# A change to a kernel

A Trainium2 kernel in raw Bass. Each change is traced through the code before it is run; then its result is given, and at the end why.

## The inputs

From the reference program:

~~~python
D_MODEL = 1024
BATCH = 1
SEQ = 2048
DEPTH = 1
GRID_W = 64
CTX_LEN = 256
N_MIXERS = 3
N_ATTN_LAYERS = len(range(0, DEPTH, N_MIXERS))
N_LRU_LAYERS = len(range(1, DEPTH, N_MIXERS))
N_CONV_LAYERS = len(range(2, DEPTH, N_MIXERS))
HEAD_DIM = 64
N_HEADS = D_MODEL // HEAD_DIM
N_KV_HEADS = 4
GROUP = N_HEADS // N_KV_HEADS
WINDOW = 128
BLOCK = 128
ROPE_BASE = 10000.0
D_RNN = D_MODEL
LRU_BLOCK_W = 256
N_LRU_BLOCKS = D_RNN // LRU_BLOCK_W
LRU_CONV_W = 4
LRU_CONV_PAD = (LRU_CONV_W // 2, LRU_CONV_W - 1 - LRU_CONV_W // 2)
LRU_C = 8.0
CONV_K = 31
CONV_PAD = (CONV_K // 2, CONV_K // 2)
N_EXPERTS = 16
D_FF_EXPERT = 2 * D_MODEL
EC_CAPACITY_FACTOR = 2
DEEPNORM_ALPHA = (2 * DEPTH) ** 0.25
DEEPNORM_BETA = (8 * DEPTH) ** -0.25
LN_EPS = 1e-5
NEG_INF = -1e30
kernel_name = "hybrid_interleaved_diffusion_trunk"
~~~

The reference program's inputs, by name, type and shape:

~~~text
x: float32 [1, 2048, 1024]
c: float32 [1, 1024]
ctx: float32 [1, 256, 1024]
c_ctx: float32 [1024]
ada_w: float32 [1, 1024, 6144]
ada_b: float32 [1, 6144]
ln1_g: float32 [1, 1024]
ln1_b: float32 [1, 1024]
ln2_g: float32 [1, 1024]
ln2_b: float32 [1, 1024]
attn_w_qkv: float32 [1, 1024, 1536]
attn_sink: float32 [1, 16]
attn_w_o: float32 [1, 1024, 1024]
lru_w_in: float32 [0, 1024, 2048]
lru_conv_w: float32 [0, 4, 1024]
lru_conv_b: float32 [0, 1024]
lru_gate_a_w: float32 [0, 2, 4, 256, 256]
lru_gate_a_b: float32 [0, 2, 1024]
lru_gate_x_w: float32 [0, 2, 4, 256, 256]
lru_gate_x_b: float32 [0, 2, 1024]
lru_lambda: float32 [0, 2, 1024]
lru_w_out: float32 [0, 1024, 1024]
conv_w_in: float32 [0, 1024, 2048]
conv_b_in: float32 [0, 2048]
conv_dw_w: float32 [0, 31, 1024]
conv_dw_b: float32 [0, 1024]
conv_ln_g: float32 [0, 1024]
conv_ln_b: float32 [0, 1024]
conv_w_out: float32 [0, 1024, 1024]
conv_b_out: float32 [0, 1024]
moe_router: float32 [1, 1024, 16]
moe_w1: float32 [1, 16, 1024, 2048]
moe_w3: float32 [1, 16, 1024, 2048]
moe_w2: float32 [1, 16, 2048, 1024]
~~~

## The kernel

This version passes the check below. Parts that the changes do not touch are left out, as marked.

~~~python
from contextlib import ExitStack
import concourse.bass as bass
from concourse import mybir
F32 = mybir.dt.float32
F32R = mybir.dt.float32r
BF16 = mybir.dt.bfloat16
F16 = mybir.dt.float16
U32 = mybir.dt.uint32
I32 = mybir.dt.int32
ALU = mybir.AluOpType
ACT = mybir.ActivationFunctionType
AX_X = mybir.AxisListType.X
P = 128
BANK = 512
# ... lines 15 to 17 left out
        _, self.T, self.D = x.shape
        self.CTX = ctx.shape[1]
        self.H = attn_sink.shape[1]
        self.DH = self.D // self.H
        self.QKV = attn_w_qkv.shape[2]
        self.G = (self.QKV // self.DH - self.H) // 2
        self.HG = self.H // self.G
        self.E = moe_router.shape[2]
        self.F = moe_w1.shape[3]
        self.CAP = 2 * self.T // self.E
        self.NT = self.T // P
        self.NC = self.CTX // P
        self.KD = self.D // P
        self.MOD = ada_w.shape[2]
        self.WIN = 3 * P
# ... lines 33 to 36 left out
def wait(eng, sem, value):
    if isinstance(value, int) and value <= 0:
        return
    eng.wait_ge(sem, value)
# ... lines 41 to 49 left out
def modulation(nc, d, io, scratch, const, wqkv_hi, wqkv_lo):
    RING = 3
# ... lines 52 to 54 left out
    with ExitStack() as ctx:
        sb = lambda n, s, t=F32: ctx.enter_context(nc.sbuf_tensor(n, s, t))
        sem = lambda n: ctx.enter_context(nc.semaphore(n))
# ... lines 58 to 60 left out
        bias = [sb(f"bias{q}", [2, BANK]) for q in range(RING)]
        mod = [sb(f"mod{q}", [2, BANK]) for q in range(RING)]
        w_raw = sb("w_raw", [P, d.KD, BANK])
        ps = [ctx.enter_context(nc.psum_tensor(f"mod_ps{q}", [P, BANK], F32)) for q in range(RING)]
# ... lines 65 to 129 left out
def projection(nc, d, io, scratch, const, wqkv_hi, wqkv_lo, k_ctx, v_ctx):
# ... lines 131 to 133 left out
    HALF = d.DH // 2
    FILL = 4
    NB = 3
    def fills_before(s):
        return 2 * s if isinstance(s, int) and s <= S0 else 2 * S0 + 6 * (s - S0)
    with ExitStack() as ctx:
        sb = lambda n, s, t=F32: ctx.enter_context(nc.sbuf_tensor(n, s, t))
        psum = lambda n, s: ctx.enter_context(nc.psum_tensor(n, s, F32))
        sem = lambda n: ctx.enter_context(nc.semaphore(n))
        rows = sb("mod_rows", [P, 4, d.D])
        x_in = [sb(f"x_in{b}", [P, d.D]) for b in range(2)]
# ... lines 145 to 158 left out
        ps_t = [psum(f"ps_t{b}", [P, FILL, P]) for b in range(NB)]
        rows_loaded, rows_ready, tables_loaded = sem("rows_loaded"), sem("rows_ready"), sem("tables_loaded")
        x_loaded = [sem(f"x_loaded{b}") for b in range(2)]
# ... lines 162 to 165 left out
        turned, moved = sem("turned"), sem("moved")
# ... lines 167 to 169 left out
        def run(eng, step, ahead=0):
# ... lines 171 to 188 left out
        def _(sp):
# ... lines 190 to 199 left out
            def load(s, b):
                wait(sp, modulated, s - 1)
                src = io["x"][0, bass.ds((s - S0) * P, P), :] if is_latent(s) else io["ctx"][0, s * P:(s + 1) * P, :]
# ... lines 203 to 249 left out
        def _(act):
            def step(s, b):
                if in_range(s):
                    act.wait_ge(x_turned, s + 1)
                    wait(act, projected, s - 1)
                    act.activation(u_hi[b][:], ps_x[:], ACT.Copy).then_inc(u_hi_done, 1)
                t = s - 1
                if in_range(t):
# ... lines 258 to 262 left out
                    else:
                        v_hi = v_ctx[:, t, :, 0:d.DH]
                    act.activation(v_hi, ps_q[:, ROT:d.QKV].rearrange("p (g n) -> p g n", g=d.G),
                                   ACT.Copy).then_inc(v_hi_done, 1)
                t = s - 2
                if in_range(t):
                    if is_latent(t):
                        wait(act, k_stored, 16 * (t - S0))
                        wait(act, q_stored, 16 * (t - S0))
                        act.wait_ge(pads_stored, 64)
                    for f, (is_q, h) in enumerate(fill_plan(t)):
                        bank = ps_t[bank_of(t, f)]
                        act.wait_ge(turned, fills_before(t) + f + 1)
                        if is_q:
                            dst, src = qt_out[:, h:h + FILL, :], bank[:]
# ... lines 278 to 284 stand in the diff
                    wait(act, turned, fills_before(t))
                    if is_latent(t):
                        act.activation(q_split[:, :, 0, :], rot_a[:, 0:d.H, :], ACT.Copy)
                    act.activation(k_split[:, :, 0, :, :], copies(rot_a[:, d.H:HK, :], 2, 2),
                                   ACT.Copy).then_inc(hi_done, 1)
            run(act, step)
        @block.vector
        def _(dve):
            dve.memset(qt_out[:, 0:2 * d.G, :], 0.0).then_inc(zeroed, 1)
            dve.wait_ge(rows_loaded, 64)
            dve.tensor_scalar(rows[:, 0:4:2, :], rows[:, 0:4:2, :], 1.0, None, ALU.add).then_inc(rows_ready, 1)
            dve.wait_ge(tables_loaded, 32)
            def step(s, b):
                if in_range(s):
                    dve.wait_ge(u_hi_done, s + 1)
                    wait(dve, projected, s - 1)
                    dve.tensor_tensor(u_lo[b][:], ps_x[:], u_hi[b][:].bitcast(F32), ALU.subtract).then_inc(u_lo_done, 1)
                t = s - 1
                if in_range(t):
# ... lines 304 to 306 left out
                    heads = ps_q[:, 0:ROT].rearrange("p (h n) -> p h n", n=d.DH)
                    if is_latent(t):
                        wait(dve, added, t)
                        cs = cos[:, bass.ds(t - S0, 1), :].broadcast_to([P, HK, d.DH])
                        dve.tensor_tensor(rot_a[:], heads, cs, ALU.mult)
                        for to, of in ((0, 1), (1, 0)):
                            sn = sin[:, bass.ds(t - S0, 1), to * HALF:(to + 1) * HALF].broadcast_to([P, HK, HALF])
                            last = dve.tensor_tensor(rot_b[:, :, to * HALF:(to + 1) * HALF],
# ... lines 315 to 335 left out
        def _(pe):
            def step(s, b):
                if in_range(s):
                    pe.wait_ge(modulated, s + 1)
                    wait(pe, u_lo_done, s)
                    for k in range(d.KD):
                        last = pe.transpose(ps_x[:, k, :], x_mod[b][:, k * P:(k + 1) * P], const["ident"][:])
                    last.then_inc(x_turned, 1)
                t = s - 1
                if in_range(t):
# ... lines 346 to 350 left out
                    for n in range(0 if is_latent(t) else 2, 3):
                        cols = slice(n * BANK, (n + 1) * BANK)
                        for k in range(d.KD):
                            for i, (u, w) in enumerate(((u_hi, wqkv_hi), (u_hi, wqkv_lo), (u_lo, wqkv_hi))):
                                last = pe.matmul(ps_q[:, cols], u[c][:, k, :], w[:, k, cols],
                                                 start=(k == 0 and i == 0), stop=(k == d.KD - 1 and i == 2))
                    last.then_inc(projected, 1)
                t = s - 2
                if in_range(t):
                    pe.wait_ge(hi_done, t + 1)
                    pe.wait_ge(lo_done, t + 1)
                    for f, (is_q, h) in enumerate(fill_plan(t)):
                        bank = ps_t[bank_of(t, f)]
                        wait(pe, moved, fills_before(t) + f + 1 - NB)
                        for i in range(FILL):
                            src = q_split[:, h + i, :, :] if is_q else k_split[:, h + i // 2, i % 2, :, :]
                            last = pe.transpose(bank[:, i, :], src.rearrange("p a n -> p (a n)").bitcast(F32),
                                                const["ident"][:])
                        last.then_inc(turned, 1)
            run(pe, step)
def attention(nc, d, io, scratch, const, k_ctx, v_ctx, aff):
    SLOT = 2 * BANK
    W0, W1, C1 = BANK - d.WIN, BANK, BANK + d.CTX
# ... lines 374 to 380 stand in the diff
        psum = lambda n, s: ctx.enter_context(nc.psum_tensor(n, s, F32))
        sem = lambda n: ctx.enter_context(nc.semaphore(n))
# ... lines 383 to 393 stand in the diff
        o_sum = sb("o_sum", [P, HP, P])
        o_hi = sb("o_hi", [P, HP, P], F32R)
        o_lo = sb("o_lo", [P, HP, P], F32R)
        z = sb("z", [P, d.D])
        t_out = sb("t_out", [P, d.D])
        r_out = sb("r_out", [P, d.D])
        tt = sb("tt", [P, d.KD, P])
        row_g1 = sb("row_g1", [P, d.D])
        row_tg = sb("row_tg", [P, d.D])
        row_tb = sb("row_tb", [P, d.D])
        row_rg = sb("row_rg", [P, d.D])
        row_rb = sb("row_rb", [P, d.D])
# ... lines 406 to 419 stand in the diff
        minus_half = sb("minus_half", [P, 1])
        rstd = sb("rstd", [P, 1])
        lg_t = sb("lg_t", [d.E, P])
        lg_max = sb("lg_max", [P, 1])
        lg_exp = sb("lg_exp", [P, d.E])
        lg_sum = sb("lg_sum", [P, 1])
        lg_inv = sb("lg_inv", [P, 1])
        ps_s = [psum(f"ps_s{b}", [P, SLOT]) for b in range(2)]
        ps_t = [psum(f"ps_pt{b}", [P, HG, P]) for b in range(2)]
        ps_o = psum("ps_o", [P, HG, P])
        ps_y = psum("ps_y", [P, BANK])
        rows_loaded, rows_mid, rows_ready = sem("rows_loaded"), sem("rows_mid"), sem("rows_ready")
# ... lines 432 to 443 stand in the diff
        mv_done, var_done, rstd_done, n_done = sem("mv_done"), sem("var_done"), sem("rstd_done"), sem("n_done")
        scaled, t_done, r_done = sem("scaled3"), sem("t_done"), sem("r_done")
        t_stored, r_stored, aff_stored = sem("t_stored"), sem("r_stored"), sem("aff_stored")
        tt_turned, tt_moved, lg_summed, lg_moved, lg_turned = (sem("tt_turned"), sem("tt_moved"), sem("lg_summed"),
                                                               sem("lg_moved"), sem("lg_turned"))
# ... lines 449 to 466 stand in the diff
            for row, src in ((row_g1, mod[0:1, 2 * d.D:3 * d.D]), (row_tg, io["ln1_g"]), (row_tb, io["ln1_b"]),
                             (row_rg, mod[0:1, 4 * d.D:5 * d.D]), (row_rb, mod[0:1, 3 * d.D:4 * d.D])):
                sp.dma_start(row[:], src.broadcast_to([P, d.D])).then_inc(rows_loaded, 16)
            sp.dma_start(sink[:], io["attn_sink"].broadcast_to([P, d.H])).then_inc(rows_loaded, 16)
# ... lines 471 to 507 stand in the diff
        @block.gpsimd
        def _(pool):
# ... lines 510 to 515 stand in the diff
            pool.affine_select(out=mask[:, 1, :], in_=mask[:, 1, :], compare_op=ALU.is_ge, fill=NEG, base=0,
                               pattern=[[-1, P]], channel_multiplier=1).then_inc(masks_made, 1)
# ... lines 518 to 542 stand in the diff
                        pool.tensor_tensor(r_out[:], r_out[:], row_rb[:], ALU.add).then_inc(r_done, 1)
            run(pool, body)
        @block.scalar
        def _(act):
            for n in range(4):
                cols = slice(n * BANK // 2, (n + 1) * BANK // 2)
                wait(act, wo_hi_done, n)
                wait(act, wo_lo_done, n)
                act.dma_start(wo_raw[:], io["attn_w_o"][0].rearrange("(k p) n -> p k n", p=P)[:, :, cols]).then_inc(wo_loaded, 16)
                act.wait_ge(wo_loaded, 16 * (n + 1))
                act.activation(wo_hi[:, :, cols], wo_raw[:], ACT.Copy).then_inc(wo_hi_done, 1)
# ... lines 554 to 584 stand in the diff
                        act.activation(o_low[:], ps_o[d.DH:P], ACT.Copy).then_inc(o_copied, 1)
                        if pg == G - 1:
# ... lines 587 to 608 stand in the diff
            dve.wait_ge(rows_mid, 3)
            dve.tensor_tensor(row_tg[:], row_tg[:], row_rg[:], ALU.mult).then_inc(rows_mid, 1)
            dve.tensor_tensor(row_tb[:], row_tb[:], row_rg[:], ALU.mult).then_inc(rows_mid, 1)
            dve.wait_ge(rows_mid, 5)
            dve.tensor_tensor(row_tb[:], row_tb[:], row_rb[:], ALU.add).then_inc(rows_mid, 1)
            dve.wait_ge(rows_mid, 6)
            dve.tensor_copy(row_rg[:], z[:]).then_inc(rows_mid, 1)
            dve.tensor_copy(row_rb[:], t_out[:]).then_inc(rows_mid, 1)
            dve.wait_ge(rows_mid, 8)
            dve.sem_inc(rows_ready, 1)
            for n in range(4):
                cols = slice(n * BANK // 2, (n + 1) * BANK // 2)
                dve.wait_ge(wo_hi_done, n + 1)
                dve.tensor_tensor(wo_lo[:, :, cols], wo_raw[:], wo_hi[:, :, cols].bitcast(F32),
                                  ALU.subtract).then_inc(wo_lo_done, 1)
# ... lines 624 to 650 stand in the diff
                dve.wait_ge(pt_hi_done, m + 1)
                wait(dve, pv_done, m - 1)
                dve.tensor_tensor(pt_lo[b][:], ps_t[b][:], pt_hi[b][:].bitcast(F32), ALU.subtract).then_inc(pt_lo_done, 1)
            def join(i, g):
                m = 4 * i + g
                dve.wait_ge(o_copied, m + 1)
                if g == 0:
                    wait(dve, o_lo_done, i)
                for odd in range(2):
                    last = dve.tensor_tensor(o_sum[odd * d.DH:(odd + 1) * d.DH, 2 * g:2 * g + 2, :],
                                             ps_o[0:d.DH, odd:HG:2, :], o_low[:, odd:HG:2, :], ALU.add)
                last.then_inc(o_added, 1)
                if g == G - 1:
# ... lines 664 to 676 stand in the diff
                                         op0=ALU.mult, op1=ALU.add).then_inc(z_done, 1)
                dve.wait_ge(z_done, n + 1)
                dve.bn_stats(stats[:, half, :], z[:, cols]).then_inc(stats_done, 1)
                if half == 1:
                    dve.wait_ge(stats_done, n + 1)
                    apart(dve, const["carried"])
                    dve.bn_aggr(mean_var[:], stats[:].rearrange("p a b -> p (a b)")).then_inc(mv_done, 1)
                    dve.wait_ge(mv_done, t + 1)
# ... lines 685 to 737 stand in the diff
                b = (KB * g + j) % 2
                if j == 0:
# ... lines 740 to 754 stand in the diff
                pe.matmul(ps_o[:], v, pt_lo[b][:], start=False, stop=(j == KB - 1)).then_inc(pv_done, 1)
            def output(t, half):
                cols = slice(half * BANK, (half + 1) * BANK)
# ... lines 758 to 803 stand in the diff
    NE = d.NT * d.E
    with ExitStack() as ctx:
        sb = lambda n, s, t=F32: ctx.enter_context(nc.sbuf_tensor(n, s, t))
        psum = lambda n, s: ctx.enter_context(nc.psum_tensor(n, s, F32))
        sem = lambda n: ctx.enter_context(nc.semaphore(n))
        ones = sb("ones_bf", [P, P], BF16)
        upto = sb("upto_bf", [P, P], BF16)
        bit = sb("bit", [P, 1], I32)
        best = sb("best", [P, d.E])
        cand = sb("cand", [P, d.E])
        kept = sb("kept", [P, d.E])
        reach = sb("reach", [P, d.NT, d.E], BF16)
        count = sb("count", [P, d.E], BF16)
        above = sb("above", [P, d.NT, d.E], BF16)
        equal = sb("equal", [P, d.NT, d.E], BF16)
        missing = sb("missing", [P, d.E])
        early = sb("early", [P, d.NT, d.E])
        chosen = sb("chosen", [P, d.NT, d.E], BF16)
# ... lines 822 to 824 left out
        tried, compared, counted, summed, judged, raised, halved = (sem("tried"), sem("compared"), sem("counted"),
# ... lines 826 to 883 left out
        def _(pe):
            def rank(of):
                flat = of[:].rearrange("p t e -> p (t e)")
                for back in range(d.NT):
                    last = pe.matmul(ps_r[:, back * d.E:NE], (ones if back else upto)[:], flat[:, 0:NE - back * d.E],
# ... lines 889 to 903 left out
def experts(nc, d, io, scratch, const, slot_of):
    KH = 4
    RAW, RING = 3, 3
# ... lines 907 to 912 left out
    TB = 3
# ... lines 914 to 924 left out
    with ExitStack() as ctx:
        sb = lambda n, s, t=F32: ctx.enter_context(nc.sbuf_tensor(n, s, t))
        psum = lambda n, s: ctx.enter_context(nc.psum_tensor(n, s, F32))
        sem = lambda n: ctx.enter_context(nc.semaphore(n))
# ... lines 929 to 949 left out
        ps_t = [psum(f"ps_et{b}", [P, 2, d.CAP]) for b in range(TB)]
# ... lines 951 to 957 left out
        turned, hi_done, lo_done = sem("e_turned"), sem("e_hi_done"), sem("e_lo_done")
# ... lines 959 to 1127 left out
            def turn(e, f, source):
                n = FILLS * e + f + d.KD // 2
                bank = ps_t[(f + d.KD // 2) % TB]
                wait(pe, lo_done, n - TB + 1)
                for k in range(2):
                    for s in range(NS):
                        last = pe.transpose(bank[:, k, s * P:(s + 1) * P], source(s, k), const["ident"][:])
                return last.then_inc(turned, 1)
# ... lines 1136 to 1185 left out
def final_norm(nc, d, io, scratch, const, out):
    NG = 4
    TG = d.NT // NG
    with ExitStack() as ctx:
        sb = lambda n, s, t=F32: ctx.enter_context(nc.sbuf_tensor(n, s, t))
        sem = lambda n: ctx.enter_context(nc.semaphore(n))
# ... lines 1192 to 1195 left out
        mean_var = [sb(f"mean_var6_{b}", [P, 2]) for b in range(2)]
        var_eps = sb("var_eps6", [P, d.NT])
        rstd = sb("rstd6", [P, d.NT])
        shift = sb("shift6", [P, d.NT])
# ... lines 1200 to 1202 left out
        stats_done, mv_done, var_done, rstd_done, shift_done = (sem("stats_done6"), sem("mv_done6"), sem("var_done6"),
                                                                sem("rstd_done6"), sem("shift_done6"))
        norm_done, gain_done, out_done, stored = sem("norm_done6"), sem("gain_done6"), sem("out_done6"), sem("stored6")
        block = ctx.enter_context(nc.Block())
        def run(eng, step, before=None):
# ... lines 1208 to 1265 left out
def trunk(nc, io, out, stop_after=9):
    d = Dims(*[io[k] for k in ("x", "ctx", "ada_w", "attn_w_qkv", "attn_sink", "moe_router", "moe_w1")])
    scratch = {
        "mod": nc.dram_tensor("mod_scr", (2, d.MOD), F32).ap(),
        "qt": nc.dram_tensor("qt_scr", (d.NT, P, d.H, P), F32).ap(),
        "kt": nc.dram_tensor("kt_scr", (P, d.G, 2, (d.NT + 2) * P), F32).ap(),
        "tok": nc.dram_tensor("tok_scr", (d.T, d.D + d.E), F32).ap(),
        "res": nc.dram_tensor("res_scr", (d.T, d.D), F32).ap(),
# ... lines 1274 to 1276 left out
        sb = lambda n, s, t=F32: ctx.enter_context(nc.sbuf_tensor(n, s, t))
        const = {"ident": sb("ident", [P, P]), "ident_bf": sb("ident_bf", [P, P], BF16),
                 "carried": ctx.enter_context(nc.semaphore("carried"))}
        k_ctx = sb("k_ctx", [P, d.G, 2, d.CTX], F32R)
        v_ctx = sb("v_ctx", [P, d.NC, d.G, 2 * d.DH], F32R)
# ... lines 1282 to 1311 left out
    inv = (np.float32(base) ** (-np.arange(head_dim // 4, dtype=np.float32) / np.float32(head_dim // 4))).astype(np.float32)
# ... lines 1313 to 1325 left out
    io = {name: nc.dram_tensor(f"in_{name}", a.shape, mybir.dt.from_np(a.dtype), kind="ExternalInput").ap()
          for name, a in arrays.items()}
# ... lines 1328 to 1331 left out
~~~

## The check

Each version is built for the chip and then run in the instruction-level simulator with its race detector on. The run must end, and the outputs must be finite and agree with the reference within bounds. A version can fail by a data race, a semaphore race, a deadlock, NaN or inf, wrong values, a read of memory that it has not written, or a refusal by the build. The simulator fills memory that was never written with NaN and refuses most reads of bytes that still belong to an earlier tile.

## Change 1, to the kernel above

~~~diff
--- before.py
+++ after.py
@@ -278,7 +278,7 @@
                         else:
                             src = bank[:].rearrange("p (g s) n -> p g s n", s=2)
                             dst = kt_out[:, h:h + 2] if is_latent(t) else k_ctx[:, h:h + 2, :, t * P:(t + 1) * P]
-                        act.activation(dst, src, ACT.Copy).then_inc(moved, 1)
+                        act.activation(dst, src, ACT.Copy, scale=d.DH ** -0.5 if is_q else 1.0).then_inc(moved, 1)
                 t = s - 1
                 if in_range(t):
                     act.wait_ge(added, t + 1)
@@ -374,7 +374,7 @@
     KEYS = d.WIN + d.CTX
     KB = KEYS // P
     HG, G, NT = d.HG, d.G, d.NT
-    SCALE = d.DH ** -0.5
+    LG = BANK // 2
     HP = d.H // 2
     with ExitStack() as ctx:
         sb = lambda n, s, t=F32: ctx.enter_context(nc.sbuf_tensor(n, s, t))
@@ -383,11 +383,11 @@
         wo_raw = sb("wo_raw", [P, HP, BANK // 2])
         wo_hi = sb("wo_hi", [P, HP, d.D], F32R)
         wo_lo = sb("wo_lo", [P, HP, d.D], F32R)
-        q_in = [sb(f"q_in{g}", [P, HG, P], F32R) for g in range(G)]
-        k_in = [sb(f"k_in{g}", [P, 2, d.WIN], F32R) for g in range(G)]
-        v_in = [sb(f"v_in{g}", [P, 3, 2 * d.DH], F32R) for g in range(G)]
+        q_in = [sb(f"q_in{b}", [P, HG, P], F32R) for b in range(2)]
+        k_in = [sb(f"k_in{b}", [P, 2, d.WIN], F32R) for b in range(2)]
+        v_in = [sb(f"v_in{b}", [P, 3, 2 * d.DH], F32R) for b in range(2)]
         x_in = sb("xa_in", [P, d.D])
-        prob = [sb(f"prob{b}", [P, HG, KEYS]) for b in range(2)]
+        prob = [sb(f"prob{g}", [P, HG, KEYS + 1]) for g in range(G)]
         pt_hi = [sb(f"pt_hi{b}", [P, HG, P], F32R) for b in range(2)]
         pt_lo = [sb(f"pt_lo{b}", [P, HG, P], F32R) for b in range(2)]
         o_low = sb("o_low", [d.DH, HG, P])
@@ -406,14 +406,12 @@
         router = sb("router", [P, d.KD, d.E])
         mask = sb("mask", [P, 3, P], BF16)
         sink = sb("sink", [P, d.H])
-        neg_sink = sb("neg_sink", [P, d.H])
-        neg_max = sb("neg_max", [P, HG])
-        bias = [sb(f"bias_{b}", [P, HG]) for b in range(2)]
-        total = [sb(f"total{b}", [P, HG]) for b in range(2)]
-        sink_in = sb("sink_in", [P, HG])
-        sink_exp = sb("sink_exp", [P, HG])
-        all_sum = sb("all_sum", [P, HG])
-        inv = [sb(f"inv{b}", [P, HG]) for b in range(2)]
+        sink_part = [sb(f"sink_part{n}", [P, d.H], BF16) for n in range(3)]
+        sink_key = sb("sink_key", [P, d.H], BF16)
+        ones = sb("ones3", [P, P], BF16)
+        neg_max = [sb(f"neg_max{b}", [P, HG]) for b in range(2)]
+        total = [sb(f"total{g}", [P, HG]) for g in range(G)]
+        inv = [sb(f"inv{g}", [P, HG]) for g in range(G)]
         stats = sb("stats", [P, 2, 6])
         mean_var = sb("mean_var", [P, 2])
         var_eps = sb("var_eps", [P, 1])
@@ -432,12 +430,11 @@
         masks_made, sink_ready, half_made = sem("masks_made"), sem("sink_ready"), sem("half_made")
         router_loaded = sem("router_loaded")
         wo_loaded, wo_hi_done, wo_lo_done = sem("wo_loaded"), sem("wo_hi_done"), sem("wo_lo_done")
-        qk_loaded = [sem(f"qk_loaded{g}") for g in range(G)]
-        v_loaded = [sem(f"v_loaded{g}") for g in range(G)]
+        qk_loaded = [sem(f"qk_loaded{b}") for b in range(2)]
+        v_loaded = [sem(f"v_loaded{b}") for b in range(2)]
         x_loaded = sem("xa_loaded")
-        scored, maxed, biased, expd = sem("scored"), sem("maxed"), sem("biased"), sem("expd")
-        sink_added, sink_expd, summed, inverted, normed = (sem("sink_added"), sem("sink_expd"), sem("summed"),
-                                                           sem("inverted"), sem("normed"))
+        scored, maxed, expd = sem("scored"), sem("maxed"), sem("expd")
+        inverted, normed = sem("inverted"), sem("normed")
         turned, pt_hi_done, pt_lo_done, pv_done = sem("p_turned"), sem("pt_hi_done"), sem("pt_lo_done"), sem("pv_done")
         o_copied, o_added, o_hi_done, o_lo_done = sem("o_copied"), sem("o_added"), sem("o_hi_done"), sem("o_lo_done")
         y_summed, y_gated, z_done, stats_done = sem("y_summed"), sem("y_gated"), sem("z_done"), sem("stats_done")
@@ -449,18 +446,19 @@
         lg_maxed, lg_expd, lg_inverted, aff_done = sem("lg_maxed"), sem("lg_expd"), sem("lg_inverted"), sem("aff_done")
         block = ctx.enter_context(nc.Block())
         def run(eng, body, ahead=0):
-            for i in range(2):
+            for i in range(3):
                 body(i)
-            with eng.Fori(2, NT - 1) as i:
+            with eng.Fori(3, NT - 1) as i:
                 body(i)
-            for i in range(NT - 1, NT + 2):
+            for i in range(NT - 1, NT + 3):
                 body(i)
         def tile(i):
             return not isinstance(i, int) or 0 <= i < NT
-        def slot(g, h):
-            return (4 * g + h + (2 if g else 0)) % 2
-        def back(i, g):
-            return (i, g - 1) if g else (i - 1, G - 1)
+        ORDER = (("S", 0), ("T", 0), ("S", 1), ("T", 1), ("P", 0), ("T", 2), ("P", 1), ("S", 2), ("T", 3),
+                 ("P", 2), ("T", 4), ("P", 3), ("S", 3), ("P", 4))
+        ORDER_ACT = (("T", 0), ("S", 0), ("T", 1), ("S", 1), ("T", 2), ("T", 3), ("S", 2), ("T", 4), ("S", 3))
+        def shift(i, g, steps):
+            return i + (g + steps) // G, (g + steps) % G
         @block.sync
         def _(sp):
             mod = scratch["mod"]
@@ -471,37 +469,41 @@
             sp.dma_start(router[:], io["moe_router"][0].rearrange("(k p) e -> p k e", p=P)).then_inc(router_loaded, 16)
             def load_qk(i, g):
                 qt = scratch["qt"][bass.ds(i, 1), :, g * HG:(g + 1) * HG, :].rearrange("t p h n -> p (t h) n")
-                sp.dma_start(q_in[g][:].bitcast(F32), qt).then_inc(qk_loaded[g], 16)
-                sp.dma_start(k_in[g][:].bitcast(F32), scratch["kt"][:, g, :, bass.ds(i * P, d.WIN)]).then_inc(qk_loaded[g], 16)
+                sp.dma_start(q_in[g % 2][:].bitcast(F32), qt).then_inc(qk_loaded[g % 2], 16)
+                sp.dma_start(k_in[g % 2][:].bitcast(F32),
+                             scratch["kt"][:, g, :, bass.ds(i * P, d.WIN)]).then_inc(qk_loaded[g % 2], 16)
             def load_v(i, g):
-                sp.dma_start(v_in[g][:].bitcast(F32), scratch["v"][bass.ds(i, 3), :, g, :]
-                             .rearrange("t p n -> p t n")).then_inc(v_loaded[g], 16)
-            for g in range(G):
+                sp.dma_start(v_in[g % 2][:].bitcast(F32), scratch["v"][bass.ds(i, 3), :, g, :]
+                             .rearrange("t p n -> p t n")).then_inc(v_loaded[g % 2], 16)
+            for g in range(2):
                 load_qk(0, g)
                 load_v(0, g)
             def body(i):
                 for g in range(G):
-                    if tile(i + 1) and tile(i):
+                    ni, ng = shift(i, g, 2)
+                    if tile(i) and tile(ni):
                         sp.wait_ge(scored, 16 * i + HG * (g + 1))
-                        load_qk(i + 1, g)
-                    pi, pg = back(i, g)
-                    if tile(pi) and tile(pi + 1):
+                        load_qk(ni, ng)
+                    pi, pg = shift(i, g, -2)
+                    if tile(pi) and tile(i):
                         sp.wait_ge(pv_done, KB * (4 * pi + pg + 1))
-                        load_v(pi + 1, pg)
-                    if g == 1 and tile(i - 2):
-                        t = i - 2
+                        load_v(i, g)
+                    t = i - 1
+                    if g == 1 and tile(t):
+                        wait(sp, z_done, 2 * t)
+                        sp.dma_start(x_in[:], io["x"][0, bass.ds(t * P, P), :]).then_inc(x_loaded, 16)
+                    t = i - 2
+                    if g == 2 and tile(t):
+                        sp.wait_ge(t_done, t + 1)
+                        sp.dma_start(scratch["tok"][bass.ds(t * P, P), 0:d.D], t_out[:]).then_inc(t_stored, 16)
+                    if g == 3 and tile(t):
+                        sp.wait_ge(r_done, t + 1)
+                        sp.dma_start(scratch["res"][bass.ds(t * P, P), :], r_out[:]).then_inc(r_stored, 16)
+                    t = i - 3
+                    if g == 2 and tile(t):
                         sp.wait_ge(aff_done, t + 1)
                         sp.dma_start(scratch["tok"][bass.ds(t * P, P), d.D:d.D + d.E],
                                      aff[:, bass.ds(t, 1), :].rearrange("p t e -> p (t e)")).then_inc(aff_stored, 16)
-                    if g == 0 and tile(i - 2):
-                        t = i - 2
-                        sp.wait_ge(t_done, t + 1)
-                        sp.dma_start(scratch["tok"][bass.ds(t * P, P), 0:d.D], t_out[:]).then_inc(t_stored, 16)
-                        sp.wait_ge(r_done, t + 1)
-                        sp.dma_start(scratch["res"][bass.ds(t * P, P), :], r_out[:]).then_inc(r_stored, 16)
-                    if g == 3 and tile(i):
-                        wait(sp, z_done, 2 * i)
-                        sp.dma_start(x_in[:], io["x"][0, bass.ds(i * P, P), :]).then_inc(x_loaded, 16)
             run(sp, body)
             for s in (t_stored, r_stored, aff_stored):
                 sp.wait_ge(s, 16 * NT)
@@ -510,6 +512,7 @@
             pool.memset(minus_half[:], -0.5).then_inc(half_made, 1)
             pool.memset(mask[:, 0:2, :], 0.0).then_inc(masks_made, 1)
             pool.memset(mask[:, 2, :], NEG).then_inc(masks_made, 1)
+            pool.memset(ones[:], 1.0).then_inc(masks_made, 1)
             pool.wait_ge(masks_made, 1)
             pool.affine_select(out=mask[:, 0, :], in_=mask[:, 0, :], compare_op=ALU.is_ge, fill=NEG, base=0,
                                pattern=[[1, P]], channel_multiplier=-1).then_inc(masks_made, 1)
@@ -518,25 +521,27 @@
             pool.wait_ge(rows_ready, 1)
             def body(i):
                 for g in range(G):
-                    if tile(i):
-                        pool.wait_ge(inverted, 4 * i + g + 1)
+                    pi, pg = shift(i, g, -1)
+                    if tile(pi):
+                        pool.wait_ge(inverted, 4 * pi + pg + 1)
                         apart(pool, const["carried"])
                         for h in range(HG):
-                            last = pool.tensor_scalar(prob[g % 2][:, h, :], prob[g % 2][:, h, :],
-                                                      inv[g % 2][:, h:h + 1], 1.0, ALU.mult, ALU.mult)
+                            last = pool.tensor_scalar(prob[pg][:, h, :], prob[pg][:, h, :],
+                                                      inv[pg][:, h:h + 1], 1.0, ALU.mult, ALU.mult)
                         last.then_inc(normed, 1)
-                    t = i - 1
-                    if tile(t) and g == 2:
+                    t = i - 2
+                    if g == 0 and tile(t):
                         pool.wait_ge(var_done, t + 1)
                         pool.wait_ge(half_made, 1)
                         pool.tensor_tensor(rstd[:], var_eps[:], minus_half[:], ALU.pow).then_inc(rstd_done, 1)
-                    if tile(t) and g == 3:
+                    if g == 1 and tile(t):
                         pool.wait_ge(n_done, t + 1)
                         wait(pool, t_stored, 16 * t)
-                        wait(pool, tt_turned, t)
+                        wait(pool, tt_turned, 2 * t)
                         pool.tensor_tensor(t_out[:], z[:], row_tg[:], ALU.mult).then_inc(scaled, 1)
                         pool.wait_ge(scaled, 2 * t + 1)
                         pool.tensor_tensor(t_out[:], t_out[:], row_tb[:], ALU.add).then_inc(t_done, 1)
+                    if g == 2 and tile(t):
                         wait(pool, r_stored, 16 * t)
                         pool.tensor_tensor(r_out[:], z[:], row_rg[:], ALU.mult).then_inc(scaled, 1)
                         pool.wait_ge(scaled, 2 * t + 2)
@@ -554,31 +559,41 @@
             def exp(i, g, h):
                 n = 16 * i + HG * g + h
                 if h == 0:
-                    wait(act, turned, KB * (4 * i + g - 1))
-                act.wait_ge(biased, n + 1)
-                act.activation(prob[g % 2][:, h, :], ps_s[slot(g, h)][:, W0:C1], ACT.Exp, scale=SCALE,
-                               bias=bias[g % 2][:, h:h + 1], accum_out=total[g % 2][:, h:h + 1]).then_inc(expd, 1)
-                if h == HG - 1:
-                    act.wait_ge(sink_added, 4 * i + g + 1)
-                    act.activation(sink_exp[:], sink_in[:], ACT.Exp).then_inc(sink_expd, 1)
+                    wait(act, turned, KB * (4 * (i - 1) + g + 1))
+                act.wait_ge(maxed, n + 1)
+                act.activation(prob[g][:, h, :], ps_s[h % 2][:, W0:C1 + 1], ACT.Exp,
+                               bias=neg_max[g % 2][:, h:h + 1], accum_out=total[g][:, h:h + 1]).then_inc(expd, 1)
             def part(i, g, j):
                 m = KB * (4 * i + g) + j
                 b = (KB * g + j) % 2
                 act.wait_ge(turned, m + 1)
                 wait(act, pv_done, m - 1)
                 act.activation(pt_hi[b][:], ps_t[b][:], ACT.Copy).then_inc(pt_hi_done, 1)
+            def move_tt(t, half):
+                act.wait_ge(tt_turned, 2 * t + half + 1)
+                if half == 0:
+                    wait(act, lg_summed, t)
+                act.activation(tt[:, 4 * half:4 * half + 4, :], ps_y[:].rearrange("p (k n) -> p k n", n=P),
+                               ACT.Copy).then_inc(tt_moved, 1)
             def body(i):
                 for g in range(G):
-                    pi, pg = back(i, g)
-                    for u in range(3):
-                        if tile(i):
-                            for h in ((0, 1), (2,), (3,))[u]:
-                                exp(i, g, h)
-                        if tile(pi):
-                            part(pi, pg, u)
+                    pi, pg = shift(i, g, -2)
+                    t = i - 3
+                    for what, n in ORDER_ACT:
+                        if tile(t) and g == 0 and (what, n) in (("S", 2), ("S", 3)):
+                            move_tt(t, n - 2)
+                        if tile(t) and g == 1 and (what, n) == ("T", 1):
+                            act.wait_ge(lg_summed, t + 1)
+                            act.activation(lg_t[:], ps_y[0:d.E, 0:P], ACT.Copy).then_inc(lg_moved, 1)
+                        if what == "S" and tile(i):
+                            exp(i, g, n)
+                        if what == "T" and tile(pi):
+                            part(pi, pg, n)
+                    if g == 1 and tile(t):
+                        act.wait_ge(lg_maxed, t + 1)
+                        act.activation(lg_exp[:], ps_y[:, LG:LG + d.E], ACT.Exp, bias=lg_max[:],
+                                       accum_out=lg_sum[:]).then_inc(lg_expd, 1)
                     if tile(pi):
-                        for j in range(3, KB):
-                            part(pi, pg, j)
                         m = 4 * pi + pg
                         act.wait_ge(pv_done, KB * (m + 1))
                         wait(act, o_added, m)
@@ -587,22 +602,18 @@
                             act.wait_ge(o_added, m + 1)
                             wait(act, y_summed, 2 * pi)
                             act.activation(o_hi[:], o_sum[:], ACT.Copy).then_inc(o_hi_done, 1)
-                    t = i - 2
-                    if g == 0 and tile(t):
-                        act.wait_ge(tt_turned, t + 1)
-                        wait(act, lg_summed, t)
-                        act.activation(tt[:], ps_s[0][:].rearrange("p (k n) -> p k n", n=P), ACT.Copy).then_inc(tt_moved, 1)
-                        act.wait_ge(lg_summed, t + 1)
-                        act.activation(lg_t[:], ps_s[1][0:d.E, 0:P], ACT.Copy).then_inc(lg_moved, 1)
-                        act.wait_ge(lg_maxed, t + 1)
-                        act.activation(lg_exp[:], ps_s[1][:, BANK:BANK + d.E], ACT.Exp, bias=lg_max[:],
-                                       accum_out=lg_sum[:]).then_inc(lg_expd, 1)
             run(act, body)
         @block.vector
         def _(dve):
             dve.wait_ge(rows_loaded, 96)
-            dve.tensor_scalar(neg_sink[:], sink[:], -1.0, None, ALU.mult).then_inc(sink_ready, 1)
-            dve.wait_ge(sink_ready, 1)
+            dve.memset(sink_key[:], 0.0).then_inc(sink_ready, 1)
+            for n in range(3):
+                dve.tensor_copy(sink_part[n][:], sink[:]).then_inc(sink_ready, 1)
+                dve.wait_ge(sink_ready, 3 * n + 2 if n else 2)
+                dve.tensor_copy(sink_key[32 * n:32 * n + 1, :], sink_part[n][32 * n:32 * n + 1, :]).then_inc(sink_ready, 1)
+                if n < 2:
+                    dve.tensor_tensor(sink[:], sink[:], sink_part[n][:], ALU.subtract).then_inc(sink_ready, 1)
+                    dve.wait_ge(sink_ready, 3 * n + 4)
             dve.tensor_scalar(row_rg[:], row_rg[:], 1.0, None, ALU.add).then_inc(rows_mid, 1)
             dve.tensor_scalar(z[:], row_tg[:], d.alpha, None, ALU.mult).then_inc(rows_mid, 1)
             dve.tensor_scalar(t_out[:], row_tb[:], d.alpha, None, ALU.mult).then_inc(rows_mid, 1)
@@ -624,27 +635,15 @@
             def score_max(i, g, h):
                 n = 16 * i + HG * g + h
                 dve.wait_ge(scored, n + 1)
-                dve.tensor_reduce(neg_max[:, h:h + 1], ps_s[slot(g, h)][:, W0:C1], AX_X, ALU.max,
-                                  negate=True).then_inc(maxed, 1)
-                dve.wait_ge(maxed, n + 1)
                 if h == 0:
                     wait(dve, expd, HG * (4 * i + g - 1))
-                dve.tensor_scalar(bias[g % 2][:, h:h + 1], neg_max[:, h:h + 1], SCALE,
-                                  neg_sink[:, HG * g + h:HG * g + h + 1], ALU.mult, ALU.min).then_inc(biased, 1)
-                if h == HG - 1:
-                    m = 4 * i + g
-                    dve.wait_ge(biased, n + 1)
-                    wait(dve, sink_expd, m)
-                    dve.tensor_tensor(sink_in[:], bias[g % 2][:], neg_sink[:, HG * g:HG * (g + 1)],
-                                      ALU.subtract).then_inc(sink_added, 1)
+                dve.tensor_reduce(neg_max[g % 2][:, h:h + 1], ps_s[h % 2][:, W0:C1 + 1], AX_X, ALU.max,
+                                  negate=True).then_inc(maxed, 1)
             def invert(i, g):
                 m = 4 * i + g
                 dve.wait_ge(expd, HG * (m + 1))
-                dve.wait_ge(sink_expd, m + 1)
-                dve.tensor_tensor(all_sum[:], total[g % 2][:], sink_exp[:], ALU.add).then_inc(summed, 1)
-                dve.wait_ge(summed, m + 1)
-                wait(dve, normed, m - 1)
-                dve.reciprocal(inv[g % 2][:], all_sum[:]).then_inc(inverted, 1)
+                wait(dve, normed, m - 3)
+                dve.reciprocal(inv[g][:], total[g][:]).then_inc(inverted, 1)
             def part(i, g, j):
                 m = KB * (4 * i + g) + j
                 b = (KB * g + j) % 2
@@ -664,13 +663,16 @@
                     dve.wait_ge(o_hi_done, i + 1)
                     wait(dve, y_summed, 2 * i)
                     dve.tensor_tensor(o_lo[:], o_sum[:], o_hi[:].bitcast(F32), ALU.subtract).then_inc(o_lo_done, 1)
-            def layer_norm_in(t, half):
+            def gate_in(t, half):
                 n = 2 * t + half
                 cols = slice(half * BANK, (half + 1) * BANK)
                 dve.wait_ge(y_summed, n + 1)
                 if half == 0:
                     wait(dve, r_done, t)
                 dve.tensor_tensor(z[:, cols], ps_y[:], row_g1[:, cols], ALU.mult).then_inc(y_gated, 1)
+            def add_in(t, half):
+                n = 2 * t + half
+                cols = slice(half * BANK, (half + 1) * BANK)
                 dve.wait_ge(y_gated, n + 1)
                 dve.wait_ge(x_loaded, 16 * (t + 1))
                 dve.scalar_tensor_tensor(out=z[:, cols], in0=x_in[:, cols], scalar=d.alpha, in1=z[:, cols],
@@ -685,53 +687,57 @@
                     dve.tensor_scalar(var_eps[:], mean_var[:, 1:2], d.eps, None, ALU.add).then_inc(var_done, 1)
             def body(i):
                 for g in range(G):
-                    pi, pg = back(i, g)
-                    for u in range(3):
-                        if tile(i):
-                            for h in ((0, 1), (2,), (3,))[u]:
-                                score_max(i, g, h)
-                        if tile(pi):
-                            part(pi, pg, u)
+                    pi, pg = shift(i, g, -2)
+                    for what, n in ORDER:
+                        if what == "S" and tile(i):
+                            score_max(i, g, n)
+                        if what == "T" and tile(pi):
+                            part(pi, pg, n)
+                        if (what, n) in (("T", 1), ("T", 4)):
+                            add_or_gate = gate_in if n == 1 else add_in
+                            if g == 3 and tile(i - 1):
+                                add_or_gate(i - 1, 0)
+                            if g == 0 and tile(i - 2):
+                                add_or_gate(i - 2, 1)
+                    t = i - 3
+                    if g == 1 and tile(t):
+                        dve.wait_ge(lg_turned, t + 1)
+                        dve.tensor_reduce(lg_max[:], ps_y[:, LG:LG + d.E], AX_X, ALU.max, negate=True).then_inc(lg_maxed, 1)
                     if tile(i):
                         invert(i, g)
-                    if g == 3 and tile(i - 1):
-                        dve.wait_ge(rstd_done, i)
-                        dve.tensor_scalar(z[:], z[:], mean_var[:, 0:1], rstd[:], ALU.subtract, ALU.mult).then_inc(n_done, 1)
                     if tile(pi):
-                        for j in range(3, KB):
-                            part(pi, pg, j)
                         join(pi, pg)
-                    t = i - 2
-                    if g == 0 and tile(t):
-                        dve.wait_ge(lg_turned, t + 1)
-                        dve.tensor_reduce(lg_max[:], ps_s[1][:, BANK:BANK + d.E], AX_X, ALU.max, negate=True).then_inc(lg_maxed, 1)
+                    if g == 1 and tile(t):
                         dve.wait_ge(lg_expd, t + 1)
                         dve.reciprocal(lg_inv[:], lg_sum[:]).then_inc(lg_inverted, 1)
                         dve.wait_ge(lg_inverted, t + 1)
                         dve.tensor_scalar(aff[:, bass.ds(t, 1), :].rearrange("p t e -> p (t e)"), lg_exp[:], lg_inv[:],
                                           None, ALU.mult).then_inc(aff_done, 1)
-                    if g in (1, 2) and tile(i - 1):
-                        layer_norm_in(i - 1, g - 1)
+                    t = i - 2
+                    if g == 0 and tile(t):
+                        dve.wait_ge(rstd_done, t + 1)
+                        dve.tensor_scalar(z[:], z[:], mean_var[:, 0:1], rstd[:], ALU.subtract, ALU.mult).then_inc(n_done, 1)
             run(dve, body)
         @block.tensor
         def _(pe):
-            pe.wait_ge(masks_made, 4)
+            pe.wait_ge(masks_made, 5)
+            pe.wait_ge(sink_ready, 9)
             def scores(i, g, h):
                 n = 16 * i + HG * g + h
-                s = ps_s[slot(g, h)]
+                s, q, k = ps_s[h % 2], q_in[g % 2], k_in[g % 2]
                 if h == 0:
-                    pe.wait_ge(qk_loaded[g], 32 * (i + 1))
+                    pe.wait_ge(qk_loaded[g % 2], 32 * (2 * i + g // 2 + 1))
                 wait(pe, expd, n - 1)
-                if g == 1 and h < 2 and tile(i - 2):
-                    pe.wait_ge(tt_moved if h == 0 else lg_expd, i - 1)
                 for part in range(2):
-                    pe.matmul(s[:, W0:W1], q_in[g][:, h, :], k_in[g][:, part, :], start=(part == 0), stop=False)
+                    pe.matmul(s[:, W0:W1], q[:, h, :], k[:, part, :], start=(part == 0), stop=False)
                 left = 2 if isinstance(i, int) and i == 0 else 0
                 right = 2 if isinstance(i, int) and i == NT - 1 else 1
                 pe.matmul(s[:, W0:W0 + P], const["ident_bf"][:], mask[:, left, :], start=False, stop=False)
                 pe.matmul(s[:, W1 - P:W1], const["ident_bf"][:], mask[:, right, :], start=False, stop=True)
                 for part in range(2):
-                    last = pe.matmul(s[:, W1:C1], q_in[g][:, h, :], k_ctx[:, g, part, :], start=(part == 0), stop=(part == 1))
+                    pe.matmul(s[:, W1:C1], q[:, h, :], k_ctx[:, g, part, :], start=(part == 0), stop=(part == 1))
+                column = HG * g + h
+                last = pe.matmul(s[:, C1:C1 + 1], ones[:], sink_key[:, column:column + 1], start=True, stop=True)
                 last.then_inc(scored, 1)
             def turn(i, g, j):
                 m = KB * (4 * i + g) + j
@@ -740,15 +746,15 @@
                     pe.wait_ge(normed, 4 * i + g + 1)
                 wait(pe, pt_lo_done, m - 1)
                 for h in range(HG):
-                    last = pe.transpose(ps_t[b][:, h, :], prob[g % 2][:, h, j * P:(j + 1) * P], const["ident"][:])
+                    last = pe.transpose(ps_t[b][:, h, :], prob[g][:, h, j * P:(j + 1) * P], const["ident"][:])
                 last.then_inc(turned, 1)
             def product(i, g, j):
                 m = KB * (4 * i + g) + j
                 b = (KB * g + j) % 2
                 if j == 0:
-                    pe.wait_ge(v_loaded[g], 16 * (i + 1))
+                    pe.wait_ge(v_loaded[g % 2], 16 * (2 * i + g // 2 + 1))
                     wait(pe, o_added, 4 * i + g)
-                v = v_in[g][:, j, :] if j < 3 else v_ctx[:, j - 3, g, :]
+                v = v_in[g % 2][:, j, :] if j < 3 else v_ctx[:, j - 3, g, :]
                 pe.wait_ge(pt_hi_done, m + 1)
                 pe.matmul(ps_o[:], v, pt_hi[b][:], start=(j == 0), stop=False)
                 pe.wait_ge(pt_lo_done, m + 1)
@@ -758,46 +764,52 @@
                 if half == 0:
                     pe.wait_ge(o_lo_done, t + 1)
                     pe.wait_ge(wo_lo_done, 4)
+                    wait(pe, lg_expd, t - 1)
                 wait(pe, y_gated, 2 * t + half)
                 for k in range(HP):
                     for n, (o, w) in enumerate(((o_hi, wo_hi), (o_hi, wo_lo), (o_lo, wo_hi))):
                         last = pe.matmul(ps_y[:], o[:, k, :], w[:, k, cols], start=(k == 0 and n == 0),
                                          stop=(k == HP - 1 and n == 2))
                 last.then_inc(y_summed, 1)
-            def route(t):
-                pe.wait_ge(t_done, t + 1)
+            def turn_tokens(t, half):
+                if half == 0:
+                    pe.wait_ge(t_done, t + 1)
+                    wait(pe, lg_expd, t)
+                    pe.wait_ge(y_gated, min(2 * t + 4, 2 * NT) if isinstance(t, int) else 2 * t + 4)
+                wait(pe, tt_moved, 2 * t + half)
+                for k in range(4):
+                    cols = slice((4 * half + k) * P, (4 * half + k + 1) * P)
+                    last = pe.transpose(ps_y[:, k * P:(k + 1) * P], t_out[:, cols], const["ident"][:])
+                last.then_inc(tt_turned, 1)
+            def logits(t):
+                pe.wait_ge(tt_moved, 2 * t + 2)
                 pe.wait_ge(router_loaded, 16)
-                pe.wait_ge(expd, 16 * (t + 2) + 4) if tile(t + 2) else pe.wait_ge(expd, 16 * NT)
                 for k in range(d.KD):
-                    last = pe.transpose(ps_s[0][:, k * P:(k + 1) * P], t_out[:, k * P:(k + 1) * P], const["ident"][:])
-                last.then_inc(tt_turned, 1)
-                pe.wait_ge(tt_moved, t + 1)
-                for k in range(d.KD):
-                    last = pe.matmul(ps_s[1][0:d.E, 0:P], router[:, k, :], tt[:, k, :], start=(k == 0), stop=(k == d.KD - 1))
+                    last = pe.matmul(ps_y[0:d.E, 0:P], router[:, k, :], tt[:, k, :], start=(k == 0), stop=(k == d.KD - 1))
                 last.then_inc(lg_summed, 1)
+            def turn_logits(t):
                 pe.wait_ge(lg_moved, t + 1)
                 apart(pe, const["carried"])
-                pe.transpose(ps_s[1][:, BANK:BANK + d.E], lg_t[:], const["ident"][0:d.E, 0:d.E]).then_inc(lg_turned, 1)
+                pe.transpose(ps_y[:, LG:LG + d.E], lg_t[:], const["ident"][0:d.E, 0:d.E]).then_inc(lg_turned, 1)
             def body(i):
                 for g in range(G):
-                    pi, pg = back(i, g)
-                    for u in range(3):
-                        if tile(i):
-                            for h in ((0, 1), (2,), (3,))[u]:
-                                scores(i, g, h)
-                        if tile(pi):
-                            turn(pi, pg, u)
-                            if u:
-                                product(pi, pg, u - 1)
-                    if tile(pi):
-                        for j in range(3, KB + 1):
-                            if j < KB:
-                                turn(pi, pg, j)
-                            product(pi, pg, j - 1)
-                    if g == 0 and tile(i - 2):
-                        route(i - 2)
-                    if g in (1, 2) and tile(i - 1):
-                        output(i - 1, g - 1)
+                    pi, pg = shift(i, g, -2)
+                    t = i - 3
+                    for what, n in ORDER:
+                        if tile(t) and g == 0 and (what, n) in (("S", 2), ("S", 3)):
+                            turn_tokens(t, n - 2)
+                        if tile(t) and g == 1 and (what, n) == ("T", 1):
+                            logits(t)
+                        if tile(t) and g == 1 and (what, n) == ("S", 2):
+                            turn_logits(t)
+                        if what == "S" and tile(i):
+                            scores(i, g, n)
+                        if what == "T" and tile(pi):
+                            turn(pi, pg, n)
+                        if what == "P" and tile(pi):
+                            product(pi, pg, n)
+                    if g in (2, 3) and tile(i - 1):
+                        output(i - 1, g - 2)
             run(pe, body)
 def choice(nc, d, const, aff, slot_of):
     NB = 30
~~~

### Trace

1. Hunks in order.
 - Projection: `act.activation(dst, src, ACT.Copy, scale=...)` folds DH**-0.5 into q.
 - Names: `SCALE` goes and `LG = 256` comes. `q_in/k_in/v_in` shrink from 4 to 2 buffers. `prob` becomes 4 of width KEYS+1 = 641.
 - Sinks: `neg_sink`, `bias`, `sink_in`, `sink_exp` and `all_sum` go. `sink_part`, `sink_key` and `ones` come, with `neg_max[2]`, `total[4]` and `inv[4]`.
 - Semaphores: `qk_loaded` and `v_loaded` become 2 each; `biased`, `summed` and others go.
 - Loop: `run` covers 0..NT+2, with `ORDER`, `ORDER_ACT` and `shift`.
 - SP: load order and stores change.
 - Pool: adds the `ones` memset; lags become 1 group and 2 tiles.
 - ACT: exp order, `move_tt`, and logits in `ps_y`.
 - DVE: sink split, max, `gate_in`/`add_in`.
 - PE: sink column, `turn_tokens`, `logits`, `turn_logits`.

2. Scale. 64**-0.5 = 0.125 is a power of two, so q is scaled exactly. Zero rows stay zero. K gets 1.0. Closed.

3. Score geometry. W0 = 512-384 = 128, W1 = 512, C1 = 768. The new column 768 is in bank 1 of `ps_s`, whose SLOT is 1024. The sink matmul has `start=True` after the context group at 512:768 has finished. The Trainium skill's PSUM page says that `first_mm` clears bits and not data over the bank, so the finished columns keep their values. The next head restarts each group. Closed.

4. Sink key. `ones` is [P,P] and `sink_key` has only rows 0, 32 and 64 nonzero, so column 768 becomes the sum of three bf16 parts on every query row. That is the sink to about 24 bits. It goes unscaled into the exp, and q is already scaled, so the units match.
 `sink` is [P, d.H], with 16 columns; `column = HG*g+h`. All partitions of `sink` hold the same row. Starts 0, 32 and 64 are legal quadrant starts, and each copy's input and output start alike.

5. `sink_ready` counts. Memset gives 1. n=0: copy part makes 2, wait 2, row copy makes 3, subtract makes 4, wait 4. n=1: copy makes 5, wait `3*1+2` = 5, row copy 6, subtract 7, wait 7. n=2: copy 8, wait 8, row copy 9. PE waits 9. All increments are DVE's, and each wait is for the total so far.
 The subtract writes `sink` in place while the prior copy of `sink` was waited on. The row copy at n=0 reads `sink_part[0]` after wait 2. Closed. `rows_loaded` at 96 covers rows and sink: the printed DMAs are 5 + 1 = 6, so 96.

6. `masks_made`. The printed increments are memset 0:2, memset 2, memset ones, and two affine selects, so 5. PE waits 5. Pool's `wait_ge(masks_made, 1)` precedes the first select, and three memsets can increment it. Could `ones` or mask 2 meet that wait before the first memset? The same wait with two memsets existed before. Pool completes an instruction's semaphore when all cores finish; the GPSIMD queue is strict FIFO by the skill, and the first memset is first to finish on each core. The lines between the two selects are partly unseen. The new memset adds a third increment of the same engine, with the same ordering, so a later in-order increment cannot lift the count before the first. If the unseen line is an unchanged wait for a count, it sits in the gap of two lines between printed 515 and 516, which the diff shows as contiguous context, so none exists. Closed.

7. Loads. SP, g: `scored >= 16i+4(g+1)` then `load_qk(shift 2)`. i=0, g=0: after group 0 scored, group 2 goes into buffer 0. PE waits `qk_loaded[g%2] >= 32*(2i+g//2+1)`: (0,2) needs 64. Buffer 0 has received group 0 (32) and group 2 (32). Are two loads in flight on one semaphore? Group 2's load is issued after group 0's scores, which waited 32, so the increments cannot mix. For V, `load_v(i,g)` waits `pv_done >= 5*(4pi+pg+1)` with pi,pg two groups back; those products waited for their load. For g=0, i: `shift(i,0,-2)` = (i-1, 2). Closed; first loads g=0,1 come up front, and i=0,g=0,1 has pi=-1, so skipped.
 SP ordering: at (i,g), it waits for scored of (i,g) and then pv of two groups back, load V(i,g), needed by products at PE step (i,g)+2. Issue is early enough.

8. Groups on PE: step (i,g) runs scores (i,g) and turn/product of group two back. `turn` waits `normed >= 4i+g+1`. Pool norm of group m runs at step m+1 after `inverted`, which DVE issues at the end of step m. PE at step m+2 needs normed m. No cycle. `prob[g]` reuse: exp of (i,g) h=0 waits turned `5*(4(i-1)+g+1)`, all five of (i-1,g). That turn ran on PE in step (i-1,g)+2. Fine. `inv[g]` waits normed m-3, that is group m-4 done. `total[g]` is overwritten by exp (i,g), after turned(i-1,g), which follows inverted. Closed.

9. `ps_s[h%2]`: PE's `scores` waits expd n-1, so head n-2 is exped. `maxed` is implied by exp. DVE max writes `neg_max[g%2]` at h=0 after expd `4*(4i+g-1)`, all groups through m-2. Closed.
 Cycle check inside a step: PE order S0,T0,S1,T1,P0,T2,P1,S2. S2 needs exp(0); ACT order T0,S0,T1,S1,T2,T3,S2. ACT T3 needs turned 3, which PE issues after S2; PE S2 needs exp0 only, and ACT's S0 stands behind T0 and waits for DVE's S0. PE S3 follows T4,P3 and needs exp 1; done. PE T2 needs pt_lo 0 on DVE, T3 needs pt_lo 1: DVE's S2 sits between T2 and T3 after PE's S2. DVE T1 does not await anything later. ACT S2 needs DVE S2, fine. PE T4 needs pt_lo 2.

10. `ps_y` timeline. Output (t,0) issues at the end of step (t+1, g=2), output (t,1) at the end of (t+1,3). `gate_in(t,0)` runs on DVE at step (t+1,3) after T1; output(t,1) waits y_gated 2t+1. `gate_in(t,1)` runs at (t+2,0) after T1. `turn_tokens(t',0)` with t'=i-3 runs at (i,0) before S2: it waits y_gated `2t'+4`, which is tile t'+1 = i-2 half 1, gated at (i,0) after T1 on DVE. DVE T1 precedes S2. No cycle. The min keeps the final trip at 2NT.
 `tt_turned` half 1 waits tt_moved 2t+1, from ACT before S2 for half 0. ACT's order: move half 0 just before its S2, after T3. ACT T3 needs PE T3, which follows PE S2, S3's position later. PE issues `turn_tokens(·,0)`, S2, T3, P2, T4, P3, then `turn_tokens(·,1)` before S3. ACT: T2, T3, move 0, S2, T4, move 1, S3. PE T4 needs pt_lo 2; P3 needs pt 3, ACT T3. PE's half 1 needs move 0. Fine. No cycle.

11. `gate_in` writes z of tile t half 0 after r_done t. z reads by Pool for t-1 end at r_out at step (t+1,2). But `gate_in(t,0)` also precedes `add_in(t,0)` at T4. n_done(t) is at the end of (t+2,0), after rstd at Pool (t+2,0); var_done from `add_in(t,1)` at T4 in the same step. Pool's step (i,0) first norms group (i-1,3), then waits var_done; DVE reaches T4, which needs PE T4 of group (i-1,2), normed a step earlier. Closed. Pool's wait `tt_turned >= 2t` before t_out at (t+2,1): tile t-1 turned at (t+2,0). Closed; and t_stored/r_stored(t-1) by SP at (t+1,2) and (t+1,3), before.

12. Logits. `logits(t)` at (i,1) before T1 on PE writes ps_y[0:16,0:128] after both moves. ACT moves at T1, before its own part 1; ACT T1 follows S0, which needs PE S0. `turn_logits` before S2 transposes into columns 256:272, after lg_moved. DVE reads at the end of step (i,1), ACT exp at the end of ORDER, then `lg_expd`. DVE's lg_max reduce awaits lg_turned alone. Output(i-1,0) at the end of (i,2) waits `lg_expd >= t-1` = i-2, that is tile i-3. Correct. Bank conflict: does anything else touch ps_y between? gate is earlier. Closed. Cycle: ACT's exp waits lg_maxed before its pv wait; DVE issues lg_max before invert and join. `lg_t` and `lg_max` reuse is a tile apart, behind lg_expd through `turn_tokens`.

13. `x_in`: SP at (t+1,1) waits z_done 2t; add_in(t-1,1) at (t+1,0). Closed. `aff` store at (t+3,2), aff_done at (t+3,1). SP's t_done wait at (t+2,2) blocks later qk loads: Pool's t_out at (t+2,1) needs n_done at the end of DVE (t+2,0), ahead of it. SP's r_done wait at (i,3): Pool (i,2) after norm (i,1). SP then issues loads for (i+1,1) late but not circularly, since the loads at g=3 precede that store.

14. Loop and edges. Fori(3, NT-1) makes i-3 >= 0, and `min` is guarded by isinstance. The peeled trips after the loop are 15..18, with `tile(i)` false from 16. At i=16, pi for g=0,1 is 15; g=2,3 gives (16,0) and (16,1), skipped. `left` special for i=0 and `right` for 15 are peeled.
 In the final trips `turn_tokens(15)` at i=18 needs y_gated 32, given at i=17. PE matmuls of `ps_o` and the join are unchanged.

15. SBUF growth. Removed: q 2×2048, k 2×3072, v 2×1536 = 13312 bytes. Added: prob 4×10256−2×10240 = 20544, `ones` 256, small tiles little. Net growth is near 7.5 KB; the total cannot be formed, as several allocations (P-wide tiles outside this list) are left out.
 Printed tiles: wo_raw 8192, wo_hi/lo 65536, q/k/v 13312, prob 41024, pt 8192, o_low 2048, o_sum/hi/lo 12288, z/t/r/tt/x 20480, five rows 20480, k_ctx 8192, v_ctx 4096, and small tiles near 3 KiB: about 207000 against roughly 212992 usable. It fits by about 6 KB, with few lines unseen.

16. Nothing found. The riskiest new access is the shared `ps_y` bank, held by gate, token turns and logits in turn; `pe.wait_ge(y_gated, ...)` and `wait(pe, lg_expd, t - 1)` close it. The tight SBUF total is the remaining doubt. The forecast is a pass.

Verdict before the run: it passes the check (chance of passing: 77 in 100).

### Result

The version passed the check.

## Why change 1 passed

A near version failed with a data race:

~~~text
PsumBankConflict: PSUM bank conflict (core 0): PE WRITE(ps_y) and the earlier Activation READ(ps_y) both use PSUM bank 7, partitions 0-31, and nothing orders them: the earlier instruction is Activation instruction #901 and engine PE is only synchronized with Activation instructions through #900.
Prior Instruction I-2765 : ACT Activation wait:S[lg_maxed]>=15 out=[dt.float32@lg_exp_set:[[16, 128], [1, 16]], dt.float32@lg_sum_set:[[1, 128], [1, 1]]] in=[dt.float32@ps_y_set+256:[[512, 128], [1, 16]], dt.float32@lg_max_set:[[1, 128], [1, 1]], 1, 0] func=ActivationFunctionType.Exp  update:S[lg_expd]++1
[cut]
~~~

From that version to this one:

~~~diff
--- before.py
+++ after.py
@@ -775,4 +775,5 @@
                 if half == 0:
                     pe.wait_ge(t_done, t + 1)
+                    wait(pe, lg_expd, t)
                     pe.wait_ge(y_gated, min(2 * t + 4, 2 * NT) if isinstance(t, int) else 2 * t + 4)
                 wait(pe, tt_moved, 2 * t + half)
~~~

The risky place is `ps_y`, one PSUM bank shared by the output products, the token turns and the logits. After `turn_logits(t)`, ACT reads `ps_y[:, LG:LG + d.E]` in the softmax exp, and PE must not write the bank before `lg_expd` rises.

In most trips `output(i-1, 0)` at (i, 2) supplies that order through `wait(pe, lg_expd, t - 1)`: it asks for i-2, so the exp of tile i-3 is done. The drain breaks this. At i = 17 the exp of tile 14 runs, but `tile(16)` is false and no output follows. The next PE write of `ps_y` is `turn_tokens(15, 0)` at i = 18. Its `y_gated` wait, capped at 32, concerns DVE, and `tt_moved` 30 is met by moves before that exp. `wait(pe, lg_expd, t)` asks for 15, which is that exp.

The near version lacks only this line. Its message names the ACT Exp waiting `S[lg_maxed]>=15`, tile 14, reading `ps_y_set+256`, and says PE is synchronized only through #900, not #901. The PE write's own line is cut, but `turn_tokens(15, 0)` makes PE's first write of `ps_y` after `turn_logits(14)`, and the added wait stands in that function.

The rule is the message's: a PE write and an ACT read of one bank in the same 32-partition quadrant must be ordered. The PSUM page of the Trainium skill gives the collision as a hardware error; the chip was not run.

The trace in hindsight. The forecast was right, but the reason for the `ps_y` bank was incomplete.

Step 12 checked "`Output(i-1,0)` at the end of (i,2)" and closed the bank; that holds only while `tile(i-1)` is true, so not at i = 17.

Step 16 is false in saying that the `y_gated` wait and "`wait(pe, lg_expd, t - 1)` close it". For the write of `turn_tokens(15, 0)` at i = 18 the closing line is `wait(pe, lg_expd, t)`, value 15. Step 12 touched it only for `lg_t` and `lg_max`. Step 14 ran the drain but checked only `y_gated` 32.

Two smaller slips did no harm. Step 6 says that lines between the two selects are partly unseen, but the diff's context ends at line 515 and line 516 is printed, so nothing is hidden there. Step 13 says that the loads for (i+1, 1) follow the `r_done` wait at (i, 3), but SP issues that q and k load before the wait; the first q and k load held behind it is the one for (i+1, 2).

Step 15 rested on left-out allocations; the build settles that space sufficed. The pass also settles the deadlock questions of steps 9 to 13 for the simulator.

To carry over. When a software pipeline shares one PSUM bank between stages, check the drain trips separately: a wait carried by a stage that `tile(...)` switches off no longer orders the next stage's write against the previous reader.
